# A change to a kernel

A Trainium2 kernel in raw Bass. Each change is traced through the code before it is run; then its result is given, and at the end why.

## The inputs

From the reference program:

~~~python
D_MODEL = 1024
BATCH = 1
SEQ = 512
DEPTH = 2
HEAD_DIM = 64
A_HEADS = 8
B_HEADS = 4
DILATED_CONFIGS = ((128, 1), (512, 4), (2048, 16))
MAX_WINDOW = 2048
Q_BLOCK = 128
A_WIDTH = A_HEADS * HEAD_DIM
B_QK_WIDTH = B_HEADS * 2 * HEAD_DIM
B_V_WIDTH = B_HEADS * 2 * HEAD_DIM
ATTN_IN = 3 * A_WIDTH + 2 * B_QK_WIDTH + B_V_WIDTH
ATTN_OUT = A_WIDTH + B_V_WIDTH
ATTN_SPLITS = (A_WIDTH, 2 * A_WIDTH, 3 * A_WIDTH, 3 * A_WIDTH + B_QK_WIDTH, 3 * A_WIDTH + 2 * B_QK_WIDTH)
LRU_WIDTH = D_MODEL
LRU_BLOCKS = 8
LRU_BLOCK_WIDTH = LRU_WIDTH // LRU_BLOCKS
LRU_C = 8.0
REC_CONV = 4
FFN_DIM = 3 * D_MODEL
FFN_CONV = 3
N_EVEN = (DEPTH + 1) // 2
N_ODD = DEPTH // 2
NORM_EPS = 1e-6
NEG_INF = -1e30
CHUNK = 64
A_HEADS_2 = 4
A_W = A_HEADS_2 * HEAD_DIM
A_LEFT_CHUNKS = 8
A_MAX_REL = 128
B_Q_LORA = 256
B_KV_LORA = 128
B_NOPE = 64
B_ROPE = 32
B_V = 64
ROPE_THETA = 10000.0
C_HEADS = 4
C_W = C_HEADS * HEAD_DIM
FORGET_BIAS_MEAN = 3.0
CONV_CH = 256
CONV_K = 31
N_BRANCH = 4
def setup_inputs(seed=0):
    out = dict(first_inputs(seed))
    for name, value in second_inputs(seed + 1).items():
        if name != "x":
            out[name + "_2"] = value
    return out
def setup_inputs(seed=0):
    import zlib
    import numpy as np
    out = dict(_drawn_inputs(seed))
    spreads = {}
    factors = {'a_q_norm': 8.0,
     'a_k_norm': 8.0,
     'b_q_norm': 3.624,
     'b_k_norm': 3.981,
     'b_sub_norm': 3.399,
     'b_lam_q1': 8.0,
     'rec_norm': 4.439,
     'rec_gate_a_b': 8.0,
     'rec_gate_x_b': 8.0,
     'ffn_conv_b': 4.51,
     'b_gate_2': 8.0,
     'rel_bias_2': 5.346,
     'g_q_lat_2': 8.0,
     'g_kv_lat_2': 8.0,
     'b_dw_2': 4.952,
     'g_conv_ln_2': 9.099,
     'b_conv_ln_2': 26.928,
     'b_forget_2': 34.472,
     'g_ffn_2': 2.755}
    for name, (base, spread) in spreads.items():
        noise = np.random.default_rng([zlib.crc32(name.encode()), seed]).standard_normal(out[name].shape)
        drawn = base * np.exp(spread * noise) if base else spread * noise
        out[name] = __import__('jax').numpy.asarray(drawn.astype(out[name].dtype))
    for name, factor in factors.items():
        out[name] = (out[name] * factor).astype(out[name].dtype)
    return out
~~~

## The kernel

This version passes the check below. Parts that the changes do not touch are left out, as marked.

~~~python
import math
from contextlib import ExitStack
import numpy as np
import concourse.bass as bass
from concourse import mybir
F32 = mybir.dt.float32
F32R = mybir.dt.float32r
I32 = mybir.dt.int32
ALU = mybir.AluOpType
ACT = mybir.ActivationFunctionType
P = 128
S = 512
NB = 4
# ... lines 14 to 24 left out
    def tick(self, *events, by=1):
        self.n += by
        for event in events:
            self.at[event] = self.n
        return self.sem, by
class Blank:
    def then_inc(self, sem, by):
        pass
    def wait_ge(self, sem, value):
        pass
# ... lines 35 to 41 left out
    def wait_ge(self, signal, event=None):
        value = signal.n if event is None else signal.at[event] if self.counted else signal.at.get(event, 0)
        if self.seen.get(signal, 0) < value:
            self.seen[signal] = value
            self.on.wait_ge(signal.sem, value)
# ... lines 47 to 62 left out
def fixed_tables():
# ... lines 64 to 71 left out
    rope = np.zeros((P, 4), np.float32)
    j = np.arange(16, dtype=np.float32)
    inv = (np.float32(1.0) / (np.float32(10000.0) ** (j / np.float32(16)))).astype(np.float32)
    rope[64:128, 0] = np.tile(inv, 4)
# ... lines 76 to 88 left out
def program(nc, x_in, small_in, fixed_in, heads_in, rel_in, pos_in, out):
    lay, nsmall = small_layout()
    ctx = ExitStack()
    with ctx:
# ... lines 93 to 99 left out
        scratch = nc.dram_tensor("forget", [4, S], F32).ap()
        fgt = sb("fgt", [P, 6, 16])
        tiny = sb("tiny", [P, 256])
        hT = sb("hT", [P, 8, S])
# ... lines 104 to 114 left out
        tmp = sb("tmp", [P, 10, S])
# ... lines 116 to 122 left out
        banks = [ctx.enter_context(nc.psum_tensor(f"ps{i}", [P, S], F32)) for i in range(8)]
# ... lines 124 to 128 left out
        one1024, one256, one128, one1 = (ones[:, i, :] for i in range(4))
        eps = tiny[:, 0:1]
# ... lines 131 to 150 left out
        mean = signal("mean")
        score, turned, mixed = signal("score"), signal("turned"), signal("mixed")
        w_high = signal("w_high")
        high = signal("high")
        squared, rooted = signal("squared"), signal("rooted")
# ... lines 156 to 166 left out
        vec = signal("vec")
# ... lines 168 to 173 left out
        xr = [hi_lo(xs, k) for k in range(8)]
# ... lines 175 to 188 left out
        def mat(name, layer, c0, kn=8, segs=None, lead=()):
            return [(name, (layer,) + lead, P * k, segs or [(c0, c0 + P)]) for k in range(kn)]
# ... lines 191 to 193 left out
        for c in range(8):
            y["first", c] = (hid[:, 8 * (c // 4) + c % 4, :], hid[:, 8 * (c // 4) + 4 + c % 4, :])
        for layer in range(2):
            for c, pair in enumerate([(hid[:, 0, :], hid[:, 2, :]), (hid[:, 1, :], hid[:, 3, :]), hi_lo(hid, 12),
# ... lines 198 to 200 left out
        def attention_steps(stage, units, beside, behind=None):
            n_blocks = NB * units
            steps, later = [], []
            late = None
            for n in range(n_blocks + LAG):
                due, later = later[:1], later[1:]
                if n < n_blocks:
# ... lines 208 to 215 stand in the diff
                        steps.append(("mix", late))
                        later += ends_of(stage, late)
                        late = None
                    steps.append(("unturn", n - LAG))
                    if (n - LAG) % NB == NB - 1:
                        late = (n - LAG) // NB
                steps += (behind or {}).get(n, [])
            if late is not None:
                steps.append(("mix", late))
                later += ends_of(stage, late)
            for i, stage_ in enumerate(later):
                steps += beside.get(n_blocks + LAG + i, [])
# ... lines 228 to 241 stand in the diff
            return [("vb", (half, i, j)) for i in range(2) for j in range(2)]
        def behind_next(p, after):
# ... lines 244 to 250 stand in the diff
        parts0 += [[f] for f in unit_steps(6)] + behind_next(6, unit_steps(7))
        beside0 = {}
        for i, part in enumerate(parts0):
            beside0.setdefault(0 if i < 2 else i - 1 if i < 6 else i - 2, []).extend(part)
# ... lines 255 to 264 stand in the diff
        def qk_ready(n):
            return pairs.index((n // 4, n % 4 // 2)), n % 2
# ... lines 267 to 290 stand in the diff
            return [2 * u % 4, (2 * u + 1) % 4] if u < 4 else [u % 4]
        def blocks_of(u):
            return range(NB * u, NB * u + NB)
        tslots = [btab[:, 0, :], btab[:, 1, :], tmp[:, 8, :], tmp[:, 9, :]]
        def rel_table(k):
            return tmp[:, 1 + k, :]
        rec_banks = (0, 1, 2, 3, 6, 7, 4, 5)
# ... lines 298 to 304 left out
        def tensor(T):
            pe = T.on
            free = [None] * 8
            ring = {"banks": [5, 6, 7], "i": -1}
            def next_bank(key):
                ring["i"] = (ring["i"] + 1) % len(ring["banks"])
                bank_of[key] = ring["banks"][ring["i"]]
                return bank_of[key]
# ... lines 313 to 319 stand in the diff
                    if key not in place:
                        put(key, P, specs[k], (group, k0))
                    slab, at = place[key]
                    wh = w_hi[:, slab % NPAIR, at:at + P]
                    wl = w_lo[:, slab % NPAIR, at:at + P]
                    rh, rl = rhs[k]
                    T.wait_ge(w_low, slab)
                    operand(k)
                    if k == 0:
                        wait_bank(bank)
                    pe.matmul(banks[bank][:], wh, rh, start=(k == 0), stop=False)
                    pe.matmul(banks[bank][:], wh, rl, start=False, stop=False)
                    last = pe.matmul(banks[bank][:], wl, rh, start=False, stop=(k == len(specs) - 1))
# ... lines 333 to 338 stand in the diff
                t.then_inc(*mean.tick(event))
            def x_chunk(m):
                return lambda k: T.wait_ge(low, ("x", m, k))
            def root(m):
                T.wait_ge(summed, (m, 7))
                T.wait_ge(ready, "ones")
                wait_bank(7)
                sum_over(7, ("root", m), one1024, [tmp[:, 0, :]])
                free[7] = (rooted, ("root", m))
            def root_by_token(m):
                T.wait_ge(inverse, ("root", m))
                wait_bank(7)
                for b in range(NB):
                    t = pe.matmul(banks[7][:, b:b + 1], rt[0:1, P * b:P * b + P], ones[0:1, 3, 0:1], start=True, stop=True)
                t.then_inc(*mean.tick(("by_token", m)))
# ... lines 354 to 377 left out
            def scores(stage, n, lanes):
                i = n % NB
                w = P * (i + 1)
                for part in range(len(lanes[0])):
                    for k, mats in enumerate(lanes):
                        q, kk = mats[part]
                        first, last = part == 0, part == len(mats) - 1
# ... lines 385 to 390 left out
            def turn(stage, n):
                i, lam_ = n % NB, is_lam(stage, n // NB)
                for k in range(1 if lam_ else 2):
                    bk = turn_bank(stage, n, k)
                    T.wait_ge(weight, (stage, n, k))
                    T.wait_ge(l_common, "common")
                    wait_bank(bk)
# ... lines 398 to 448 left out
            def qk_turn(p):
# ... lines 450 to 465 left out
            pe.matmul(banks[7][:, 0:2], one1, lp, start=True, stop=True).then_inc(*mean.tick("lam"))
# ... lines 467 to 470 left out
            t.then_inc(*mean.tick("tokens"))
# ... lines 472 to 477 left out
            def y_first(k):
                T.wait_ge(low, ("y", "first", k))
            def out_first(o, k0, k1):
                linear(out_banks[o], ("attn_out", o), mat("attn_w_out", 0, P * o), [y["first", c] for c in range(8)],
                       y_first, k0, k1)
            for what, a in steps0:
# ... lines 484 to 492 left out
                elif what == "score":
                    u = a // NB
                    q, k_ = (u, 4 + u) if u < 4 else (4 + u, 8 + u)
                    if a % NB == 0:
# ... lines 497 to 499 left out
                    scores("first", a, [[(att[64 * h:64 * h + 64, q, :], att[64 * h:64 * h + 64, k_, :])] for h in range(2)])
                elif what == "turn":
                    turn("first", a)
                elif what == "mix":
                    if a < 4:
                        mix("first", a, lambda j, k: att[:, 16 + j, 128 * a + 64 * k:128 * a + 64 * k + 64],
                            lambda j: T.wait_ge(moved if j % 2 else vec, ("va", j)))
                    else:
# ... lines 508 to 531 stand in the diff
                        linear(bank, ("down", L, part, o), mat("ffn_w_down", L, P * o, 24)[12 * part:12 * part + 12],
                               [hi_lo(hid, k) for k in range(12)],
                               lambda k: T.wait_ge(low, ("hid", L, 12 * part + k)))
                        free[bank] = (resid, ("down", L, part, o))
            network(0, 1)
            def rec_0(c):
                bg, bx = 2 * (c % 2), 2 * (c % 2) + 1
                linear(bg, ("rec_g", c), mat("rec_w_in", 0, P * c), xr, x_chunk(2))
                free[bg] = (act, ("rec_g", c))
                if c == 0:
                    root(2)
                linear(bx, ("rec_x", c), mat("rec_w_in", 0, 1024 + P * c), xr, x_chunk(2))
                free[bx] = (taps, ("rec", c))
            def rec_1(c):
                pair = hi_lo(hid, 8 + c % 2)
                for bank, name, gate in ((4, "rec_a", "rec_gate_a_w"), (5, "rec_i", "rec_gate_x_w")):
                    linear(bank, (name, c), [(gate, (0, c), 0, [(0, P)])], [pair], lambda k: T.wait_ge(low, ("rec_x", c)))
                    free[bank] = (act, (name, c))
            def rec_out(o, k0, k1):
                linear(rec_banks[o], ("rec_out", o), mat("rec_w_out", 0, P * o),
                       [(hid[:, c, :], hid[:, 8 + c, :]) for c in range(8)],
                       lambda k: T.wait_ge(pool, ("rec_y", k)), k0, k1)
# ... lines 554 to 564 left out
            def hybrid(L):
                m = 4 + 2 * L
                va_segs = [(512, 768), (1696, 1952)]
                def plain(key, c0=0, segs=None):
                    bk = next_bank(key)
                    linear(bk, key, mat("w_in_2", L, c0, segs=segs), xr, x_chunk(m))
                    return bk
                def c_head(n, c0):
                    bk = plain(("c_head", L, n), c0)
                    free[bk] = (scaled, ("c_head", L, n))
                def gated(n, c):
# ... lines 576 to 589 left out
                for what, a in steps2:
                    if what == "latent":
                        bk = plain(("latent", L, a), (768, 896, 1024)[a])
                        free[bk] = (scaled, ("latent", L, a))
                    elif what == "latent_norms":
                        for which, (lhs, parts) in enumerate(((one256, (0, 1)), (one128, (2,)))):
                            bk = next_bank(("latent_norm", L, which))
                            for n in parts:
                                T.wait_ge(squared, ("latent", L, n))
                            wait_bank(bk)
                            sum_over(bk, ("latent", L, which), lhs, [att[:, 11 + n, :] for n in parts])
                            free[bk] = (rooted, ("latent", L, which))
                    elif what == "rope":
                        bk = plain(("rope", L), segs=[(1952, 1956), 60, (1152, 1184), (1168, 1184), (1152, 1168)])
                        free[bk] = (vec, ("rope", L))
                    elif what == "b_key":
                        bk = next_bank(("b_key", L, a))
# ... lines 607 to 609 left out
                    elif what == "b_query":
                        q0 = 96 * a
                        bk = next_bank(("b_query", L, a))
# ... lines 613 to 616 left out
                    elif what == "b_values":
# ... lines 618 to 624 left out
                        for half in range(2):
                            bk = next_bank(("b_values", L, half))
                            wait_bank(bk)
# ... lines 628 to 638 left out
                    elif what == "d_input":
                        c, half = a
                        bk = plain(("d", L, c, half), (1956, 2212)[half] + P * c)
# ... lines 642 to 648 left out
                    elif what == "conv_var":
                        for c in range(2):
                            T.wait_ge(squared, ("conv", L, c))
# ... lines 652 to 658 left out
                    elif what == "score":
                        u, c = a // NB, a // NB % 2
                        lanes = []
                        for k in range(2):
                            o = 64 * k
                            if u < 2:
                                if a % NB == 0:
                                    T.wait_ge(scaled, ("c_head", L, c))
                                    T.wait_ge(scaled, ("c_head", L, 2 + c))
                                lanes.append([(att[o:o + 64, c, :], att[o:o + 64, 2 + c, :])])
                            elif u < 4:
                                h = 2 * c + k
                                if a % NB == 0:
                                    T.wait_ge(moved, ("b_query", L, h))
                                    T.wait_ge(vec, ("b_query", L, h))
                                    T.wait_ge(moved if h % 2 else vec, ("b_key", L, h))
                                    T.wait_ge(moved if h else vec, ("rope_key", L, h))
                                lanes.append([(att[0:96, 8 + h, :], att[0:96, 12 + h, :])])
                            else:
                                p0 = 64 * k + 32 * c
                                if a % NB == 0:
                                    T.wait_ge(scaled, ("c_head", L, 4 + c))
                                    T.wait_ge(scaled, ("c_head", L, 6 + c))
# ... lines 682 to 687 left out
                    elif what == "mix":
                        u, c = a, a % 2
                        if u in (2, 3):
                            mix(L, u, lambda j, k: att[:, 20 + j // 2, 256 * (j % 2) + 128 * c + 64 * k:
                                                       256 * (j % 2) + 128 * c + 64 * k + 64],
                                lambda j: T.wait_ge(moved if j // 2 else vec, ("b_values", L, j // 2)))
# ... lines 694 to 704 left out
                for part in range(2):
# ... lines 706 to 711 left out
                    for o in range(8):
                        bank = (0, 1, 2, 3)[o % 4]
                        linear(bank, ("down2", L, part, o), mat("w_down_2", L, P * o, 32)[16 * part:16 * part + 16],
                               [hi_lo(hid, k) for k in range(16)],
                               lambda k: T.wait_ge(low, ("hid2", L, 16 * part + k)))
# ... lines 717 to 720 left out
        def scalar(A):
            ac = A.on
            high_done = {"n": 0}
            def slab_high(n):
# ... lines 725 to 727 left out
                ac.activation(w_hi[:, n % NPAIR, :], raw[:, n % NRAW, :], ACT.Copy).then_inc(*w_high.tick(n))
# ... lines 729 to 733 left out
            def unit_weights(group, i):
                while high_done["n"] < opens[group, 0][i] + NPAIR:
                    slab_high(high_done["n"])
                    high_done["n"] += 1
            def square_chunk(m, c):
                gname, g0 = gains[m]
                if m == 0:
                    A.wait_ge(l_x[c // 2], "x")
                    A.wait_ge(l_small, "small")
                else:
                    A.wait_ge(resid, ("chunk", m, c))
                if gname:
                    ac.activation(xr[c][0], hT[:, c, :], ACT.Identity, scale=col(gname, g0 + c)).then_inc(
# ... lines 747 to 753 stand in the diff
                else:
                    if c > 2:
                        A.wait_ge(summed, (m, c - 2))
                    ac.activation(tmp[:, 1 + c % 2, :], hT[:, c, :], ACT.Square).then_inc(*squared.tick(("x", m, c)))
            def root(m):
                A.wait_ge(mean, ("root", m))
                A.wait_ge(ready, "ones")
                if m > 1:
                    A.wait_ge(inverse, ("root", m - 1))
                ac.activation(tmp[:, 3, :], banks[7][:], ACT.Sqrt, bias=eps, scale=1.0).then_inc(*rooted.tick(("root", m)))
            def copy(dst, src, event, scale=1.0):
                ac.activation(dst, src, ACT.Copy, scale=scale).then_inc(*moved.tick(event))
            def take_high(dst, src, event):
                ac.activation(dst, src, ACT.Copy).then_inc(*high.tick(event))
# ... lines 768 to 783 left out
            ac.dma_start(small[:], small_in).then_inc(*l_small.tick("small", by=16))
            for q in range(4):
                ac.dma_start(hT[:, 2 * q:2 * q + 2, :], x_in[:, 2 * q:2 * q + 2, :]).then_inc(*l_x[q].tick("x", by=16))
            ac.dma_start(common[:], fixed_in).then_inc(*l_common.tick("common", by=16))
            ac.dma_start(rp[64:128, :].bitcast(I32), pos_in.broadcast_to([64, S])).then_inc(*l_pos.tick("pos", by=16))
# ... lines 789 to 793 left out
            def qk(p, i, j):
# ... lines 795 to 801 left out
                ac.activation(tmp[:, 4 + i, :], banks[pair_banks[p][i]][:], ACT.Square).then_inc(*squared.tick(("qk", p, i)))
            def qk_root(p):
                A.wait_ge(vec, ("qk_mean", p))
                ac.activation(head_sum[p % 2], head_sum[p % 2], ACT.Sqrt).then_inc(*rooted.tick(("qk", p)))
            def qk_turn(p):
# ... lines 807 to 811 left out
            def values_out(group, event, bank0, dst):
                for b in (1, 3):
                    A.wait_ge(product, (group, "block", b))
                    copy(dst(b), banks[bank0 + b][:], event + (b,), scale=rtok[:, b:b + 1])
            weights("va")
            A.wait_ge(mean, "lam")
            ac.activation(le, banks[7][:, 0:2], ACT.Exp).then_inc(*act.tick("lam"))
            A.wait_ge(mean, "tokens")
            A.wait_ge(ready, "ones")
            ac.activation(rtok, banks[4][:, 0:NB], ACT.Sqrt, bias=eps, scale=1.0).then_inc(*rooted.tick("tokens"))
# ... lines 822 to 830 left out
            for what, a in steps0:
# ... lines 832 to 845 left out
                elif what == "score":
                    rise("first", a)
                elif what == "unturn":
                    unturn("first", a, [0])
                elif what == "mix":
                    A.wait_ge(mixed, ("first", a))
                    if a < 4:
                        take_high(y["first", a][0], banks[4][:], ("y", "first", a))
                    else:
                        if a > 4:
                            A.wait_ge(mean, ("sub", a - 1))
                        ac.activation(tmp[:, 1, :], banks[4][:], ACT.Square).then_inc(*squared.tick(("sub", a)))
                elif what == "submean":
# ... lines 859 to 865 stand in the diff
                    take_high(y["first", a][0], tmp[:, 2, :], ("y", "first", a))
                elif what == "out":
                    weights(("attn_out", a[0]), a[1])
            for o in range(8):
                weights(("attn_out", o), 7 if o < 6 else 0)
                if o:
# ... lines 872 to 874 left out
            ac.activation(s2, s2, ACT.Exp, scale=-1.0).then_inc(*act.tick("softplus"))
            def network(L, m):
                bc = lay["ffn_conv_b"][0] + 48 * L
                wc = lay["ffn_conv_w"][0] + 144 * L
                for part in range(2):
                    for c in range(12 * part, 12 * part + 12):
                        for half in range(2):
# ... lines 882 to 885 left out
                            A.wait_ge(scaled, ("up", L, c, half))
                            if c >= 3:
                                A.wait_ge(low, ("hid", L, c - 3))
                            ac.activation(tmp[:, 4 + j % 6, :], banks[j % 6][:], ACT.Identity,
                                          bias=small[:, bc + ch:bc + ch + 1],
# ... lines 891 to 893 left out
                        A.wait_ge(taps, ("up", L, c, 0))
                        ac.activation(g, g, ACT.Gelu_apprx_tanh).then_inc(*act.tick(("gelu", L, c)))
# ... lines 896 to 906 left out
            def rec_0(c):
# ... lines 908 to 913 left out
                ac.activation(att[:, c, :], banks[bg][:], ACT.Gelu_apprx_tanh).then_inc(*act.tick(("rec_g", c)))
# ... lines 915 to 921 left out
            def rec_1(c):
# ... lines 923 to 928 left out
                ac.activation(r, banks[4][:], ACT.Tanh, bias=hb[:, c:c + 1], scale=0.5).then_inc(*act.tick(("rec_a", c)))
                A.wait_ge(product, ("rec_i", c))
                ac.activation(gi, banks[5][:], ACT.Tanh, bias=hb[:, 8 + c:9 + c], scale=0.5).then_inc(*act.tick(("rec_i", c)))
                A.wait_ge(vec, "softplus")
                A.wait_ge(act, ("rec_a", c))
                ac.activation(r, r, ACT.Tanh, bias=sp8[:, c:c + 1], scale=sp8[:, c:c + 1]).then_inc(*act.tick(("rec_t", c)))
                A.wait_ge(act, ("rec_t", c))
                ac.activation(u, r, ACT.Sqrt).then_inc(*act.tick(("rec_u", c)))
# ... lines 937 to 955 left out
            ac.activation(rp[64:128, :], tmp[64:128, 4, :], ACT.Sin).then_inc(*act.tick("rope"))
            def hybrid(L):
                m = 4 + 2 * L
                def gated(n, c, i):
# ... lines 960 to 964 left out
                    ac.activation(tmp[:, 6 + i % 2, :], banks[bank_of["gate", L, n, c]][:], ACT.Sigmoid,
                                  bias=col("b_gate", 32 * L + 8 * n + c)).then_inc(*act.tick(("gate", L, n, c)))
# ... lines 967 to 973 left out
                for what, a in steps2:
                    if what == "latent":
                        weights(("latent", L, a))
                        A.wait_ge(scaled, ("latent", L, a))
                        ac.activation(att[:, 11 + a, :], att[:, 8 + a, :], ACT.Square).then_inc(*squared.tick(("latent", L, a)))
                    elif what == "latent_norms":
                        for which in range(2):
                            A.wait_ge(mean, ("latent", L, which))
                            ac.activation(tmp[:, 4 + which, :], banks[bank_of["latent_norm", L, which]][:], ACT.Sqrt,
                                          bias=eps, scale=1.0).then_inc(*rooted.tick(("latent", L, which)))
# ... lines 984 to 992 left out
                    elif what == "b_key":
                        weights(("b_key", L, a))
                        if a % 2:
                            A.wait_ge(product, ("b_key", L, a))
                            copy(att[0:64, 12 + a, :], banks[bank_of["b_key", L, a]][0:64, :], ("b_key", L, a))
                    elif what == "b_values":
                        weights(("b_values", L))
                        A.wait_ge(product, ("b_values", L, 1))
                        copy(att[:, 21, :], banks[bank_of["b_values", L, 1]][:], ("b_values", L, 1))
                    elif what == "b_query":
                        weights(("b_query", L, a))
                        A.wait_ge(product, ("b_query", L, a))
                        copy(att[0:64, 8 + a, :], banks[bank_of["b_query", L, a]][0:64, :], ("b_query", L, a))
                    elif what == "d_input":
                        c, half = a
                        weights(("d", L, c, half))
                        if half:
                            A.wait_ge(scaled, ("d", L, c))
                            ac.activation(tmp[:, 8 + c, :], banks[bank_of["d", L, c, 1]][:], ACT.Tanh, scale=0.5).then_inc(
# ... lines 1012 to 1016 left out
                    elif what == "conv_var":
                        for c in range(2):
                            A.wait_ge(vec, ("centred", L, c))
                            ac.activation(tmp[:, 1 + c, :], dcon[:, c, :], ACT.Square).then_inc(*squared.tick(("conv", L, c)))
                    elif what == "conv_norm":
                        A.wait_ge(mean, ("conv_var", L))
                        ac.activation(tmp[:, 4, :], banks[0][:], ACT.Sqrt, bias=eps, scale=1.0).then_inc(
# ... lines 1024 to 1032 left out
                    elif what == "forget" and a == "f2":
                        A.wait_ge(vec, ("f1", L))
                        ac.activation(fgt[:, 2, :], fgt[:, 2, :], ACT.Exp, scale=-1.0).then_inc(*act.tick(("f2", L)))
                    elif what == "tap" and a[0] == 1 and a[1]:
# ... lines 1037 to 1041 left out
                        ac.activation(z, uu[:, c, 0:S - n], ACT.Copy, scale=col("w_dw", 62 * L + 31 * c + 30 - n)).then_inc(
# ... lines 1043 to 1060 left out
                for part in range(2):
                    for c in range(16 * part, 16 * part + 16):
# ... lines 1063 to 1067 left out
                        ac.activation(b, b, ACT.Square).then_inc(*act.tick(("up2", L, c)))
# ... lines 1069 to 1081 left out
            for c in range(8):
                A.wait_ge(vec, ("final", c))
                ac.dma_start(out[:, c, :], tmp[:, 1 + c, :]).then_inc(*l_out[c].tick("out", by=16))
            for c in range(8):
                A.wait_ge(l_out[c], "out")
        def vector(V):
            ve = V.on
            def chain(t):
                t.then_inc(*step.tick())
# ... lines 1091 to 1093 left out
            def chunk(m, c):
                gname, g0 = gains[m]
                hi, lo = xr[c]
                if m == 0 and c % 2:
                    V.wait_ge(l_x[c // 2], "x")
                    if c > 2:
                        V.wait_ge(summed, (m, c - 2))
                    chain(ve.tensor_tensor(tmp[:, 1 + c % 2, :], hT[:, c, :], hT[:, c, :], ALU.mult))
                    mine = True
                else:
                    mine = False
                if gname:
# ... lines 1106 to 1112 stand in the diff
                        V.wait_ge(squared, ("x", m, c))
                    if c > 1:
                        V.wait_ge(summed, (m, c - 1))
                    else:
                        V.wait_ge(squared, ("x", m, 0))
                    ve.tensor_tensor(tmp[:, 0, :], tmp[:, 0, :], tmp[:, 1 + c % 2, :], ALU.add).then_inc(
                        *summed.tick((m, c)))
            def residual(bank, o, event, m, before, emit=True):
# ... lines 1121 to 1123 left out
                ve.tensor_tensor(hT[:, o, :], banks[bank][:], hT[:, o, :], ALU.add).then_inc(*resid.tick(event, ("chunk", m, o)))
                last_sum[o] = event
            last_sum = [None] * 8
            def root(m):
                V.wait_ge(rooted, ("root", m))
                ve.reciprocal(rt[:], tmp[:, 3, :]).then_inc(*inverse.tick(("root", m)))
            def scale(bank, group, m, event):
                V.wait_ge(product, group)
                V.wait_ge(inverse, ("root", m))
                ve.tensor_tensor(banks[bank][:], banks[bank][:], rt[:], ALU.mult).then_inc(*scaled.tick(event))
            def by_token(m, last_use):
                V.wait_ge(mean, ("by_token", m))
                for event in last_use:
                    V.wait_ge(moved, event)
                ve.tensor_copy(rtok, banks[7][:, 0:NB]).then_inc(*vec.tick(("by_token", m)))
            def values_out(group, event, bank0, dst):
                for b in (0, 2):
                    V.wait_ge(product, (group, "block", b))
                    ve.tensor_scalar(dst(b), banks[bank0 + b][:], rtok[:, b:b + 1], None, ALU.mult).then_inc(
                        *vec.tick(event + (b,)))
            def minimum(stage, n, tables, wait_tables):
                w = P * (n % NB + 1)
                for k in range(2):
# ... lines 1147 to 1153 left out
                    elif stage == 0:
                        V.wait_ge(turned, ("first", 31, 0))
# ... lines 1156 to 1205 left out
            def qk(p, i, j):
# ... lines 1207 to 1210 left out
                V.wait_ge(squared, ("qk", p, i))
# ... lines 1212 to 1219 left out
            def qk_norm(p):
                r = head_sum[p % 2]
                V.wait_ge(rooted, ("qk", p))
# ... lines 1223 to 1231 left out
            def qk_turn(p):
# ... lines 1233 to 1236 left out
                ve.tensor_scalar(att[:, 4 * kind + 2 * half + 1, :], banks[pair_banks[p][1]][:], g, None, ALU.mult).then_inc(
                    *vec.tick(("qk", p, 1)))
            V.wait_ge(rooted, "tokens")
            ve.tensor_scalar(etok, banks[4][:, 0:NB], EPS, EPS, ALU.add, ALU.mult).then_inc(*vec.tick("etok"))
            ve.reciprocal(rtok, rtok).then_inc(*vec.tick(("by_token", 0)))
# ... lines 1242 to 1250 left out
            for what, a in steps0:
# ... lines 1252 to 1257 left out
                elif what == "vb":
                    half, i, j = a
                    if j:
                        V.wait_ge(moved, ("vb", half, i))
                        ve.tensor_scalar(att[:, 21 + 2 * i, 256 * half:256 * half + 256], banks[vb_banks[half, i]][:, 256:512],
                                         rtok[:, 2 * i + 1:2 * i + 2], None, ALU.mult).then_inc(*vec.tick(("vb", half, i)))
                elif what == "score":
                    u = a // NB
                    slots = first_slot(u)
                    tables = [tslots[slots[0]], tslots[slots[-1]]]
                    minimum("first", a, tables, lambda k: V.wait_ge(l_table[slots[k % len(slots)]], ("first", u)))
                elif what == "weigh":
                    weigh("first", a)
                elif what == "unturn":
                    if a < 16:
                        unturn("first", a, 1)
# ... lines 1274 to 1283 stand in the diff
                    take_low(y["first", a], b, ("y", "first", a))
            for o in range(8):
                residual(out_banks[o], o, ("attn", o), 1, ("attn_out", o))
                chunk(1, o)
            def log1p_exp_neg(dst, e_in, x2, r):
                chain(ve.tensor_scalar(r, e_in, 2.0, None, ALU.add))
                V.wait_ge(step)
                chain(ve.reciprocal(r, r))
                V.wait_ge(step)
                chain(ve.tensor_tensor(r, e_in, r, ALU.mult))
                V.wait_ge(step)
                chain(ve.tensor_tensor(x2, r, r, ALU.mult))
                V.wait_ge(step)
                chain(ve.tensor_scalar(dst, x2, LOG1P[8], None, ALU.mult))
# ... lines 1298 to 1316 left out
            def network(L, m):
                wc = lay["ffn_conv_w"][0] + 144 * L
                for part in range(2):
                    for c in range(12 * part, 12 * part + 12):
                        for half in range(2):
# ... lines 1322 to 1326 left out
                            V.wait_ge(act, ("up", L, c, half))
# ... lines 1328 to 1331 left out
                            ve.scalar_tensor_tensor(
                                out=b[:, 2:S], in0=ps[:, 0:S - 2], scalar=small[:, wc + 3 * ch:wc + 3 * ch + 1],
                                in1=b[:, 2:S], op0=ALU.mult, op1=ALU.add).then_inc(*taps.tick(("up", L, c, half)))
                        g, v = tmp[:, 4 + 2 * c % 6, :], tmp[:, 4 + (2 * c + 1) % 6, :]
                        V.wait_ge(act, ("gelu", L, c))
                        V.wait_ge(taps, ("up", L, c, 1))
# ... lines 1338 to 1344 left out
            def rec_0(c):
# ... lines 1346 to 1356 left out
                ve.scalar_tensor_tensor(out=xc[:, 3:S], in0=ps[:, 0:S - 3], scalar=col("rec_conv_w", 4 * c),
                                        in1=xc[:, 3:S], op0=ALU.mult, op1=ALU.add).then_inc(*taps.tick(("rec", c)))
# ... lines 1359 to 1423 left out
            def hybrid(L):
                m = 4 + 2 * L
                def c_head(n):
                    V.wait_ge(product, ("c_head", L, n))
                    V.wait_ge(inverse, ("root", m))
                    ve.scalar_tensor_tensor(out=att[:, n, :], in0=banks[bank_of["c_head", L, n]][:],
                                            scalar=-0.125 if n % 4 < 2 else 1.0, in1=rt[:], op0=ALU.mult,
                                            op1=ALU.mult).then_inc(*scaled.tick(("c_head", L, n)))
# ... lines 1432 to 1438 left out
                def gated(n, c, i):
# ... lines 1440 to 1462 left out
                for what, a in steps2:
                    if what == "latent":
                        V.wait_ge(product, ("latent", L, a))
                        ve.tensor_tensor(att[:, 8 + a, :], banks[bank_of["latent", L, a]][:], rt[:], ALU.mult).then_inc(
                            *scaled.tick(("latent", L, a)))
# ... lines 1468 to 1480 left out
                    elif what == "rope":
                        bk = bank_of["rope", L]
                        scale(bk, ("rope", L), m, ("rope", L))
                        V.wait_ge(scaled, ("rope", L))
                        ve.tensor_scalar(fx, banks[bk][0:4, :], b_forget, None, ALU.add).then_inc(*vec.tick(("forget", L)))
# ... lines 1486 to 1489 left out
                            ve.tensor_copy(att[0:64, 12 + a, :], banks[bank_of["b_key", L, a]][0:64, :]).then_inc(
                                *vec.tick(("b_key", L, a)))
                    elif what == "b_values":
                        V.wait_ge(product, ("b_values", L, 0))
                        ve.tensor_copy(att[:, 20, :], banks[bank_of["b_values", L, 0]][:]).then_inc(*vec.tick(("b_values", L, 0)))
# ... lines 1495 to 1785 left out
        for engine in (tensor, scalar, vector, gpsimd, sync):
# ... lines 1787 to 1844 left out
    for i, at, width, (name, lead, k0, segs) in pieces:
# ... lines 1846 to 1857 left out
~~~

## The check

Each version is built for the chip and then run in the instruction-level simulator with its race detector on. The run must end, and the outputs must be finite and agree with the reference within bounds. A version can fail by a data race, a semaphore race, a deadlock, NaN or inf, wrong values, a read of memory that it has not written, or a refusal by the build. The simulator fills memory that was never written with NaN and refuses most reads of bytes that still belong to an earlier tile. The race detector takes semaphore waits and drains, with what follows from them, as order. Queue order serves between TensorE's matmuls and transposes, except in the row-tile case below; on another engine it does not order a compute instruction's write after an earlier compute instruction's read, whatever the distance. It also counts as data races, when nothing orders them, two engines on one PSUM bank and 32-partition quadrant, reads included; two matmuls from different row tiles of one tiling mode into one bank and quadrant; and two Pool instructions in which different Q7 cores both read or both write the same 16 partitions, the cores being counted from each operand's start partition. A wait on an engine's compute instruction covers its earlier compute instructions. Most reads of SBUF or PSUM bytes last written under another tensor's name are refused, padding included.

## Change 1, to the kernel above

~~~diff
--- before.py
+++ after.py
@@ -208,8 +208,8 @@
                     steps.append(("score", n))
                 if 0 <= n - 1 < n_blocks:
                     steps.append(("weigh", n - 1))
+                steps += beside.get(n, [])
                 steps += due
-                steps += beside.get(n, [])
                 if n >= LAG:
                     steps.append(("turn", n - LAG))
                     if late is not None:
@@ -228,14 +228,14 @@
                 steps.append(stage_)
             return steps
         def ends_of(stage, u):
-            return [("submean", u), ("subnorm", u)] if stage == "first" and u >= 4 else []
+            return [("submean", u), ("subrec", u), ("subnorm", u)] if stage == "first" and u >= 4 else []
         def is_lam(stage, u):
             return stage == "first" and u >= 4
         def turn_bank(stage, n, k):
-            return 2 + ((k + n) % 2 if is_lam(stage, n // NB) else k)
+            return 2 + k
         pairs = [(0, 0), (1, 0), (0, 1), (1, 1), (2, 0), (3, 0), (2, 1), (3, 1)]
-        pair_banks = [((5, 6), (7, 5), (6, 7))[p % 3] for p in range(8)]
-        vb_banks = {(0, 0): 5, (0, 1): 6, (1, 0): 6, (1, 1): 5}
+        pair_banks = [(5, 6), (7, 2)] + [((5, 6), (7, 5), (6, 7))[p % 3] for p in range(6)]
+        vb_banks = {(0, 0): 7, (0, 1): 6, (1, 0): 5, (1, 1): 6}
         def unit_steps(p):
             return [("qk", (p, i, j)) for i in range(2) for j in range(2)]
         def vb_steps(half):
@@ -244,7 +244,8 @@
             return [[after[0], ("qk_root", p), ("qk_norm", p)], [after[1], ("qk_turn", p)], [after[2]], [after[3]]]
         before0 = unit_steps(0)
         for p in range(2):
-            before0 += [f for part in behind_next(p, unit_steps(p + 1)) for f in part]
+            after = unit_steps(p + 1)
+            before0 += after[:1] + [("qk_root", p), ("qk_norm", p)] + after[1:] + [("qk_turn", p)]
         parts0 = []
         for p, after in ((2, unit_steps(3)), (3, unit_steps(4)), (4, unit_steps(5)), (5, vb_steps(0))):
             parts0 += behind_next(p, after)
@@ -255,10 +256,11 @@
         last_vb = vb_steps(1)
         beside0[22] = [last_vb[0], ("qk_root", 7), ("qk_norm", 7)]
         beside0[23] = [("qk_turn", 7), last_vb[1]]
-        beside0[25], beside0[26] = last_vb[2:3], last_vb[3:]
-        out_banks = (5, 6, 0, 1, 2, 3, 4, 7)
-        early0 = {27: [(0, 0, 4)], 28: [(1, 0, 4)], 29: [(0, 4, 5), (1, 4, 5)], 30: [(0, 5, 6), (1, 5, 6)], 32: [(2, 0, 4)],
-                  33: [(3, 0, 4), (0, 6, 7), (1, 6, 7)], 34: [(2, 4, 7), (3, 4, 7)], 35: [(4, 0, 7), (5, 0, 7)]}
+        beside0[24], beside0[25] = last_vb[2:3], last_vb[3:]
+        out_banks = (5, 6, 7, 0, 1, 2, 4, 3)
+        early0 = {26: [(0, 0, 4)], 27: [(1, 0, 4)], 28: [(0, 4, 5), (1, 4, 5)], 29: [(2, 0, 5)],
+                  30: [(0, 5, 6), (1, 5, 6), (2, 5, 6)], 32: [(3, 0, 5)], 33: [(4, 0, 5)],
+                  34: [(0, 6, 7), (1, 6, 7), (2, 6, 7), (3, 5, 7), (4, 5, 7)], 35: [(5, 0, 7)], 36: [(7, 0, 7)]}
         for n, v in early0.items():
             beside0[n] = [("out", a) for a in v]
         steps0 = attention_steps("first", 8, beside0)
@@ -267,24 +269,24 @@
         forget = ["gather"] + [None] * 5 + ["f0", "f1", "f2", "f3", "f4", "back"] + [None] * 5 + ["sums"]
         tap_list = [("tap", (c, n)) for n in range(31) for c in range(2)]
         c_heads = {4: 1184, 6: 1440, 5: 1312, 7: 1568}
-        beside2 = {0: [("latent", 0)], 1: [("latent", 1)], 2: [("latent", 2)], 3: [("latent_norms", 0), ("rope", 0)],
-                   4: [("latent_parts", 1), ("b_key", 0), ("b_key", 1)], 5: [("latent_parts", 0), ("b_values", 0)],
-                   6: [("b_query", 0), ("b_query", 1)], 7: [("b_key", 2), ("b_key", 3)], 8: [("b_query", 2), ("b_query", 3)],
-                   9: [("d_input", (0, 0))], 10: [("d_input", (0, 1))], 11: [("c_head", 4)], 12: [("c_head", 6)],
-                   13: [("d_input", (1, 0))], 14: [("d_input", (1, 1))], 15: [("c_head", 5)], 16: [("c_head", 7)],
-                   25: [("gated", (1, 0)), ("gated", (1, 1))]}
-        for c in range(8):
-            beside2[17 + c] = [("gated", (0, c))]
+        beside2 = {0: [("latent", 0), ("latent", 1)], 1: [("latent", 2)], 2: [("latent_norms", 0), ("rope", 0)],
+                   3: [("latent_parts", 1), ("d_input", (0, 0))], 4: [("latent_parts", 0), ("d_input", (0, 1))],
+                   5: [("b_key", 0), ("b_key", 1), ("b_values", 0), ("b_query", 0)],
+                   6: [("b_query", 1), ("b_key", 2), ("b_key", 3)], 7: [("d_input", (1, 0))], 8: [("d_input", (1, 1))],
+                   9: [("b_query", 2), ("b_query", 3)], 10: [("c_head", 4)], 11: [("c_head", 6)], 12: [("gated", (0, 0))],
+                   13: [("c_head", 5)], 14: [("c_head", 7)]}
+        for n, g in enumerate([(0, c) for c in range(1, 8)] + [(1, c) for c in range(4)]):
+            beside2[15 + n] = [("gated", g)]
         behind2 = {}
         for i, f in enumerate(forget):
             if f:
-                behind2.setdefault(8 + i * 8 // len(forget), []).append(("forget", f))
-        for i, f in enumerate(tap_list[:26]):
-            behind2.setdefault(16 + i * 10 // 26, []).append(f)
+                behind2.setdefault(4 + i * 8 // len(forget), []).append(("forget", f))
+        for i, f in enumerate(tap_list[:44]):
+            behind2.setdefault(10 + i * 16 // 44, []).append(f)
         steps2 = attention_steps("second", 6, beside2, behind2)
-        rest = tap_list[26:]
-        for i, (n, c) in enumerate([(1, c) for c in range(2, 8)] + [(2, c) for c in range(5)]):
-            steps2 += rest[max(0, 4 * i - 8):max(0, 4 * i - 4)] + [("gated", (n, c))]
+        rest = tap_list[44:]
+        for i, (n, c) in enumerate([(1, c) for c in range(4, 8)] + [(2, c) for c in range(5)]):
+            steps2 += rest[2 * i:2 * i + 2] + [("gated", (n, c))]
         steps2 += [("conv_mean", 0), ("gated", (2, 5)), ("conv_var", 0), ("gated", (2, 6)), ("conv_norm", 0), ("gated", (2, 7)),
                    ("conv_out", 0)]
         def first_slot(u):
@@ -313,7 +315,7 @@
             def wait_bank(bank):
                 if free[bank] is not None:
                     T.wait_ge(*free[bank])
-            def linear(bank, group, specs, rhs, operand, k0=0, k1=None):
+            def linear(bank, group, specs, rhs, operand, k0=0, k1=None, between=None):
                 k1 = len(specs) if k1 is None else k1
                 for k in range(k0, k1):
                     key = (group, k)
@@ -333,6 +335,8 @@
                     done = ([group] if k == len(specs) - 1 else []) + ([("slab", slab)] if key in closes else [])
                     if done:
                         last.then_inc(*product.tick(*done))
+                    if between:
+                        between(k)
             def sum_over(bank, event, lhs, rhs):
                 for i, r in enumerate(rhs):
                     t = pe.matmul(banks[bank][:], lhs, r, start=(i == 0), stop=(i == len(rhs) - 1))
@@ -508,24 +512,35 @@
                         mix("first", a, lambda j, k: att[:, 20 + j, 128 * (a - 4):128 * (a - 4) + 128],
                             lambda j: T.wait_ge(vec, ("vb", (a - 4) // 2, j // 2)))
                 elif what == "submean":
-                    bk = 7
+                    bk = 3
                     T.wait_ge(squared, ("sub", a))
                     wait_bank(bk)
                     sum_over(bk, ("sub", a), one128, [tmp[:, 1, :]])
                     free[bk] = (rooted, ("sub", a))
                 elif what == "out":
                     out_first(*a)
-            for c, o in enumerate(range(8)):
-                out_first(o, 7 if o < 6 else 0, 8)
+            for o in range(8):
+                out_first(o, 0 if o == 6 else 7, 8)
                 free[out_banks[o]] = (resid, ("attn", o))
+            def square_sum(k):
+                for c in [k - 1] if 0 < k < 7 else [6, 7] if k else []:
+                    T.wait_ge(squared, ("x", 1, c))
+                    if c == 0:
+                        wait_bank(7)
+                    t = pe.matmul(banks[7][:], one1024, tmp[:, c % 3, :], start=(c == 0), stop=(c == 7))
+                    t.then_inc(*mean.tick(*([("square", c)] + ([("root", 1)] if c == 7 else []))))
+                if k == 7:
+                    free[7] = (rooted, ("root", 1))
             def network(L, m):
                 for part in range(2):
                     for c in range(12 * part, 12 * part + 12):
                         for half in range(2):
                             bank = (2 * c + half) % 6
-                            linear(bank, ("up", L, c, half), mat("ffn_w_up", L, P * (c + 24 * half)), xr, x_chunk(m))
+                            first = c == 0 and half == 0
+                            linear(bank, ("up", L, c, half), mat("ffn_w_up", L, P * (c + 24 * half)), xr, x_chunk(m),
+                                   between=square_sum if first and m == 1 else None)
                             free[bank] = (taps, ("up", L, c, half))
-                            if c == 0 and half == 0:
+                            if first and m != 1:
                                 root(m)
                     for o in range(8):
                         bank = (0, 1, 2, 3)[o % 4]
@@ -747,7 +762,10 @@
                         *high.tick(("x", m, c)))
                 if m == 0 and c % 2:
                     return
-                if c == 0:
+                if m == 1:
+                    A.wait_ge(mean, ("square", c - 3) if c > 2 else "tokens")
+                    ac.activation(tmp[:, c % 3, :], hT[:, c, :], ACT.Square).then_inc(*squared.tick(("x", m, c)))
+                elif c == 0:
                     if m:
                         A.wait_ge(mean, ("root", m - 1) if m > 1 else "tokens")
                     ac.activation(tmp[:, 0, :], hT[:, c, :], ACT.Square).then_inc(*squared.tick(("x", m, c)))
@@ -859,7 +877,7 @@
                     A.wait_ge(mean, ("sub", a))
                     if a > 4:
                         A.wait_ge(low, ("y", "first", a - 1))
-                    ac.activation(tmp[:, 2, :], banks[7][:], ACT.Sqrt, bias=eps,
+                    ac.activation(tmp[:, 2, :], banks[3][:], ACT.Sqrt, bias=eps,
                                   scale=1.0).then_inc(*rooted.tick(("sub", a)))
                 elif what == "subnorm":
                     A.wait_ge(vec, ("subnorm", a))
@@ -1106,7 +1124,7 @@
                     V.wait_ge(high, ("x", m, c))
                     ve.scalar_tensor_tensor(out=lo, in0=hT[:, c, :], scalar=col(gname, g0 + c), in1=hi.bitcast(F32),
                                             op0=ALU.mult, op1=ALU.subtract).then_inc(*low.tick(("x", m, c)))
-                if c:
+                if c and m != 1:
                     if mine:
                         V.wait_ge(step)
                     else:
@@ -1274,10 +1292,12 @@
                 elif what == "mix":
                     if a < 4:
                         take_low(y["first", a], banks[4][:], ("y", "first", a))
+                elif what == "subrec":
+                    V.wait_ge(rooted, ("sub", a))
+                    chain(ve.reciprocal(tmp[:, 2, 0:256], tmp[:, 2, 0:256]))
                 elif what == "subnorm":
                     b = tmp[:, 2, :]
-                    V.wait_ge(rooted, ("sub", a))
-                    chain(ve.reciprocal(b, b))
+                    chain(ve.reciprocal(b[:, 256:S], b[:, 256:S]))
                     V.wait_ge(step)
                     ve.scalar_tensor_tensor(out=b, in0=banks[4][:], scalar=gs, in1=b, op0=ALU.mult, op1=ALU.mult).then_inc(
                         *vec.tick(("subnorm", a)))
~~~

### Trace

1. The diff, in order.
- `attention_steps`: `beside` now comes before `due`.
- `ends_of`: gains `subrec`.
- `turn_bank`: lambda turns stay on bank 2.
- `pair_banks`, `vb_banks`: pair 1 becomes (7, 2), and the vb banks move among 5, 6 and 7.
- `before0`: `qk_turn` moves after all of the next unit.
- Last vb steps at 24 and 25; new `out_banks` and `early0`.
- `beside2`, `behind2` and the remainder lists are repacked.
- `linear` gains `between`; submean moves from bank 7 to bank 3.
- `square_sum` accumulates the norm-1 squares on PE, in bank 7, inside the first `up` group.
- Scalar squares for m=1 go to `tmp[:, c % 3]`; Vector drops its m=1 sum.
- The reciprocal is split into columns 0:256 and 256:512.

2. Value of LAG. The old tap list ends at step 16+25*10//26 = 25, and `behind` is read only inside `range(24 + LAG)`, which gives LAG=2. The first stage then loops n=0..33, and its three later items take beside 34, 35 and 36. `early0` ends at 36, so no out entry is lost.

3. Does an early out read y before its step? Unit 5's last turn is at n=25, mix at 26, submean 27, subrec 28, subnorm 29; `(0, 5, 6)` is at 30. Unit 6 has mix 30 and subnorm 33; the k=6 outs are at 34. Unit 4 finishes at 25, before 28. Each read also has `T.wait_ge(low, ("y", "first", k))`. Moving `beside` ahead of `due` creates no inverse dependency here.

4. Banks 2 and 3. Lambda turns use k=0 only, so bank 2. The last turn into bank 3 is block 15 at n=17; submean 4 comes at n=23 and calls `wait_bank(3)`. Scalar's Sqrt now reads `banks[3]`, matching. Out 7 enters bank 3 at 36, after submean 7 at step 34, with `free[3]` = rooted sub 7. Bank 2 takes out 5 at 35, after turn 31 at n=33. `wait_bank` closes these reuses.

5. Pair banks: p0 (5,6), p1 (7,2), p2 (5,6), p3 (7,5), p4 (6,7), p5 (5,6), p6 (7,5), p7 (6,7). Postponing turn 0 past qk(1) is possible because p1 uses neither 5 nor 6. qk(2) starts after turn 0. vb(0,0) takes 7 after turn 4; vb(0,1) takes 6 after turn 5. vb(1,0) takes 5 and vb(1,1) takes 6 after turn 7 at step 23. Out 0, 1 and 2 follow on 5, 6 and 7 at 26, 27 and 29. The ordering is consistent; private scratch in the qk helpers lies in omitted lines.

6. Split reciprocal. `subrec` waits for rooted, then inverts columns 0:256. `subnorm` inverts 256:512 and calls `V.wait_ge(step)`, whose value covers both chained increments. All 512 columns are inverted once, and the product waits for both.

7. Second-stage schedule. The gates are (0,0), then seven c=1..7, then (1,0..3) at steps 15..25, then (1,4..7),(2,0..4) and three more: 24 in all. Taps: 44 behind, then 18 in nine pairs, 62 in all. The last behind index is 10+43*16//44 = 25, inside the loop. No item is dropped.

8. Norm-1 values. `square_sum` runs k=1→[0], ..., k=6→[5], k=7→[6,7]: eight matmuls, start at 0, stop at 7, the last ticking `("root", 1)`. Bank 7 held out 2, and `wait_bank(7)` is resid attn 2. Tmp 2 was read for y 7, but scalar's square 2 waits for resid of chunk 2, which needs out k=7 and therefore low y 7. Reuse at c=3..7 waits for `("square", c - 3)`. Values and hazards close.

9. Does that reuse wait form a cycle? Scalar's output loop issues `weights(("attn_out", o), 7 if o < 6 else 0)` and then has an omitted `if o:` body, most naturally `square_chunk(1, o - 1)`. On that reading square 3 is issued after weights for o=4 and before weights for o=5, 6, 7 and `up`. It now stops at `A.wait_ge(mean, ("square", 0))`.

10. What must PE issue to tick `("square", 0)`? Every remaining out piece, then `up` k=0 and k=1, because k=0 gives `[]`. After piece (4,7) these are (5,7), (6,0..7), (7,7), up 0 and up 1: 1+8+1+2 = 12 blocks of 128 weight columns. PE waits on `w_low` for each slab, and that derives from `w_hi`, which scalar itself writes.

11. Does scalar's lookahead cover 12 blocks? The printed analogue is `while high_done["n"] < opens[group, 0][i] + NPAIR`: at most NPAIR slabs counting the current one. Reaching up 1 needs NPAIR slabs to span about 13 blocks, or 6.5 KiB each for w_hi and w_lo. Slab width and NPAIR are omitted.

12. An SBUF estimate may bound them. If att and hid lie on separate bytes, hT 16, xs 32, hid 64 (16 hi/lo pairs), att at least 44, tmp 20, btab 4, rt 2, rp 2 and ones 2 make at least 186 KiB, before small, common and tiny. The Trainium skill's SBUF page gives about 208 KiB usable. That guess leaves roughly 17 KiB for raw, w_hi and w_lo. With 512-column slabs, three pairs plus two raw slabs is 16 KiB, and three slabs hold 12 blocks. The twelfth block after (4,7) lands at the same offset three slabs on, one past the window.

13. The old wait there was `summed (m, c-2)`, supplied by Vector from residuals and needing no future weight slab. The new wait makes scalar depend on PE reaching the `up` group, whose conversion may still sit behind that wait in scalar's own stream. Chunks 4..7 have the same form, but with more weights already issued, so chunk 3 is tightest.

14. Weighing. Bank moves, step order, the split reciprocal and the sums all close. The riskiest new dependency is scalar's square 3 waiting for PE's square 0. Its safety rests on a weight window that the memory estimate makes just too short, though those constants and the loop body are not printed. The forecast is a run that stops at the norm-1 squares, with moderate confidence.

Verdict before the run: it deadlocks (chance of passing: 46 in 100).

### Result

The version passed the check. It also gave the right result on a Trainium2 chip.

## Why change 1 passed

A near version failed with a data race:

~~~text
PsumBankConflict: PSUM bank conflict (core 0): Activation READ(ps7) and the earlier DVE READ(ps7) both use PSUM bank 7, partitions 0-31, and nothing orders them: the earlier instruction is DVE instruction #308 and engine Activation is only synchronized with DVE instructions through #302.
[cut]
~~~

From that version to this one:

~~~diff
--- before.py
+++ after.py
@@ -878,5 +878,5 @@
                     if a > 4:
                         A.wait_ge(low, ("y", "first", a - 1))
-                    ac.activation(tmp[:, 2, :], banks[7][:], ACT.Sqrt, bias=eps,
+                    ac.activation(tmp[:, 2, :], banks[3][:], ACT.Sqrt, bias=eps,
                                   scale=1.0).then_inc(*rooted.tick(("sub", a)))
                 elif what == "subnorm":
~~~

The easiest place to break was the submean move from bank 7 to bank 3. PE now sets `bk = 3`, runs `wait_bank(bk)`, then `sum_over(...)` ticks `("sub", a)`. Scalar runs `A.wait_ge(mean, ("sub", a))` and takes the Sqrt from `banks[3][:]`. By code inference, PE's wait for bank 3's earlier reader and the mean signal order that reader before the Sqrt. Afterwards `free[bk] = (rooted, ("sub", a))` holds the next PE write until the Sqrt is done.

The near version left Scalar on `banks[7][:]`. The mean signal then did not cover Vector's latest read of bank 7, and the message names an Activation read and a DVE read of ps7 with DVE synchronized only through #302, not #308. The DVE read is likely pair 7's second half, `banks[pair_banks[p][1]][:]` in `qk_turn`, since pair 7 uses (6, 7) and its turn sits at step 23 beside submean 4.

The deciding rule is stated by the message and the check: two engines on one bank and quadrant, reads included, need an order. The Trainium skill's PSUM page says the same and reports ScalarE-read with VectorE-read collisions on trn2. The near version was not run on a chip. It would also have taken the Sqrt of a bank that does not hold the submean.

The trace in hindsight. Steps 12 to 14 went wrong. The count in step 10 is right: 1+8+1+2 = 12 blocks. Step 11 then admits that slab width and `NPAIR` are not printed, yet step 12 picks 512 columns and three pairs from a memory remainder, and places the twelfth block "at the same offset three slabs on, one past the window". Neither the packing nor the starting offset follows from that sum. Step 13 turned the guess into "chunk 3 is tightest", and step 14 made it the forecast. The printed `while high_done["n"] < opens[group, 0][i] + NPAIR` shows only a lookahead of unstated size, so the suspicion should have stayed open and unranked. The completed run refutes the deadlock.

Step 2 also overstates: index 25 inside `range(24 + LAG)` proves LAG is at least 2. Old `early0` ending at 35 with two trailing items fits 2. Step 5 puts vb(1,0) after turn 7, but `beside0[22]` begins with `last_vb[0]`, so vb(1,0) takes bank 5 at step 22, before that turn; pair 7 uses (6, 7), so the turn does not need bank 5.

Step 4 did visit the decisive place, but closed it with "matching" and did not say which read `wait_bank(3)` orders before Scalar's.

To carry over. When a change moves a PSUM intermediate to another bank, check that the producer's `wait_bank`, its write, the consumer's read and the `free` entry all name the same bank, because, where the producer is PE as here, the consumer's wait on it covers an earlier reader of a bank only if PE's own waits covered that reader.
